# A change to a kernel

A Trainium2 kernel in raw Bass. Each change is traced through the code before it is run; then its result is given, and at the end why.

## The inputs

From the reference program:

~~~python
D_MODEL = 1024
BATCH = 1
SEQ = 256
DEPTH = 1
GRID_W = 64
CTX_LEN = 256
D_MIX = D_MODEL
HEAD_DIM = 64
RW_W = D_MIX // 4
RW_H = RW_W // HEAD_DIM
RW_DH = HEAD_DIM
RW_LW = 64
RW_LA = 64
RW_LG = 128
NA_W = D_MIX // 2
NA_H = NA_W // HEAD_DIM
NA_KR = 8
NA_KC = 16
SC_W = D_MIX - RW_W - NA_W
SC_K = 3
PEER_H = 8
PEER_NKEYS = 128
PEER_N = PEER_NKEYS * PEER_NKEYS
PEER_DQ = 256
PEER_TOPK = 16
PEER_CHUNK = 128
NORM_EPS = 1e-6
GN_EPS = 64e-5
NEG_INF = -1e30
IN_SPLITS = (RW_W, RW_W, RW_W, 2 * RW_LW, 2 * RW_LA, RW_LG, NA_W, NA_W, NA_W, SC_W, SC_W, SC_W)
D_IN = sum(IN_SPLITS)
DEPTH_2 = 4
N_MIXERS = 3
Q_BLK = 128
EPS = 1e-6
NEG = -1e30
FORCE = 1e4
NSA_HEADS = 16
NSA_DK = 64
NSA_KV = 4
NSA_REP = NSA_HEADS // NSA_KV
CMP_LEN = 32
CMP_STRIDE = 16
CMP_HID = 256
SEL_LEN = 64
SEL_TOPK = 16
WIN = 512
NSA_QW = NSA_HEADS * NSA_DK
NSA_KVW = NSA_KV * NSA_DK
NSA_IN = NSA_QW + 6 * NSA_KVW + 3 * NSA_HEADS
SB_HEADS = 16
SB_DH = D_MODEL // SB_HEADS
DIFF_HEADS = 8
D_FF = 2816
def setup_inputs(seed=0):
    out = dict(first_inputs(seed))
    for name, value in second_inputs(seed + 1).items():
        if name != "x":
            out[name + "_2"] = value
    return out
def setup_inputs(seed=0):
    import zlib
    import numpy as np
    out = dict(_drawn_inputs(seed))
    spreads = {}
    factors = {'norm1_g': 5.956,
     'norm2_g': 62.832,
     'rw_w_up': 61.401,
     'rw_a0': 64.0,
     'rw_k_k': 200.0,
     'rw_k_a': 64.0,
     'rw_lnx_g': 200.0,
     'na_rpb': 64.0,
     'diff_subln_g_2': 46.849,
     'rw_w0': 7.281,
     'rw_a_up': 3.614}
    for name, (base, spread) in spreads.items():
        noise = np.random.default_rng([zlib.crc32(name.encode()), seed]).standard_normal(out[name].shape)
        drawn = base * np.exp(spread * noise) if base else spread * noise
        out[name] = jnp.asarray(drawn.astype(out[name].dtype))
    for name, factor in factors.items():
        out[name] = (out[name] * factor).astype(out[name].dtype)
    return out
~~~

## The kernel

This version passes the check below. Parts that the changes do not touch are left out, as marked.

~~~python
from contextlib import ExitStack, contextmanager
import numpy as np
import concourse.bass as bass
from concourse import mybir
F32 = mybir.dt.float32
F32R = mybir.dt.float32r
U32 = mybir.dt.uint32
ALU = mybir.AluOpType
ACT = mybir.ActivationFunctionType
AX = mybir.AxisListType
P = 128
D = 1024
KD = D // P
T = 256
TT = T // P
DH = 64
WN = 256
# ... lines 18 to 30 left out
FF_ITEMS = 3 * FF_STEPS
MOD_COLS = 9 * D
MOD_ITEMS = MOD_COLS // (2 * P)
M_COLS = 2 * D
# ... lines 35 to 50 left out
        self.sem = sem
        self.base = 0
    def at(self, n):
        return self.base + n
    def passed(self, n):
        self.base += n
class Steps:
    def __init__(self, sem):
        self.sem = sem
        self.n = 0
        self.turns = 0
    def done(self, eng, ins):
        ins.then_inc(self.sem, 1)
        self.n += 1
        eng.wait_ge(self.sem, self.n + self.turns)
# ... lines 66 to 78 left out
class Core:
# ... lines 80 to 147 left out
    def split_lo(self, pool, n, turn=0):
        pool.wait_ge(self.hi_made, turn * W_SLOTS + (n - self.split_from + 1))
        pool.tensor_tensor(self.w_halves(n)[1], self.w_item(n), self.w_halves(n)[0],
                           ALU.subtract).then_inc(self.lo_made, 1)
    def split_wait(self, pe, n, turn=0):
        pe.wait_ge(self.lo_made, turn * W_SLOTS + (n - self.split_from + 1))
    def start_splits(self, ctx):
        self.w_hi, self.w_lo = (self.sb(ctx, name, [P, S_SLOTS, ITEM], F32R) for name in ("w_hi", "w_lo"))
        self.h_split = [self.sb(ctx, name, [P, KD, T], F32R) for name in ("h_hi", "h_lo")]
# ... lines 157 to 209 left out
                                        in1=core.norm_pre[:, layer, s, :], op0=ALU.add, op1=ALU.mult)
    return last
# ... lines 212 to 217 stand in the diff
        self.weight = 1.0 if post == 1 else 0.5
        if room is None:
            room = [core.sb(ctx, name, [P, n]) for name, n in (("tail_yg", TT * D), ("tail_whole", KD * T),
                                                               ("tail_junk", D))]
        yg, whole, self.junk = room
        self.yg = yg.rearrange("p (t n) -> p t n", t=TT)
        self.xn = self.yg
        self.whole = whole.rearrange("p (k n) -> p k n", k=KD)
# ... lines 226 to 228 left out
        names = ("y_ready", "yg_made", "squares_ready", "x_new", "xn_made", "turned_ready", "h_whole_made",
                 "roots_ready", "h_split_made")
        (self.y_ready, self.yg_made, self.squares, self.x_new, self.xn_made, self.turned,
         self.whole_made, self.roots, self.h_made) = [core.semaphore_of(n) for n in names]
        self.n_post = 2 * TT if post is not None else 0
    def post_square(self, act, t, half, n):
        core = self.core
        act.wait_ge(self.y_ready.sem, self.y_ready.at(2 * t + half + 1))
        square = self.ss[:, 0, t, half:half + 1]
        act.activation(self.junk[:, half * BANK:(half + 1) * BANK], core.y[:, 2 * t + half, :], ACT.Square,
                       scale=1.0 / 32, accum_out=square).then_inc(self.squares.sem, 1)
        act.wait_ge(self.squares.sem, self.squares.at(n))
# ... lines 241 to 246 left out
    def pre_square(self, act, t, n):
        core = self.core
        if self.n_post:
            act.wait_ge(self.x_new.sem, self.x_new.at(t + 1))
        act.activation(self.junk[:, 0:D], core.x[:, t, :], ACT.Square, scale=1.0 / 32,
                       accum_out=self.ss[:, 1, t, 0:1]).then_inc(self.squares.sem, 1)
        act.wait_ge(self.squares.sem, self.squares.at(n))
        act.activation(self.root[:, 1, t:t + 1], self.ss[:, 1, t, 0:1], ACT.Sqrt,
                       bias=core.eps[:, 0:1]).then_inc(self.roots.sem, 1)
    def scalar_apart(self, act):
        core = self.core
        per = 2 if self.pre is None else 3
        act.preload_act_table_set("sqrt_and_others")
        for t in range(TT):
            for half in range(2):
                self.post_square(act, t, half, per * t + half + 1)
            if self.pre is not None:
                if t == TT - 1:
                    core.split_hi(act, core.w_taken + LEAD - 1)
                self.pre_square(act, t, per * (t + 1))
        if self.pre is not None:
# ... lines 268 to 274 stand in the diff
            square = self.ss[:, 0, t, half:half + 1]
            act.activation(self.junk[:, half * BANK:(half + 1) * BANK], core.y[:, 2 * t + half, :], ACT.Square,
                           scale=1.0 / 32, accum_out=square).then_inc(self.squares.sem, 1)
            act.wait_ge(self.squares.sem, self.squares.at(i + 1))
# ... lines 279 to 285 left out
        if self.pre is None:
# ... lines 287 to 290 left out
    def modulate(self, act):
        core = self.core
        for k in range(KD):
# ... lines 294 to 300 stand in the diff
        core = self.core
        dve.wait_ge(self.roots.sem, self.roots.at(n))
        core.dve_steps.done(dve, dve.reciprocal(self.rate[:, 0, t:t + 1], self.root[:, 0, t:t + 1]))
        dve.scalar_tensor_tensor(out=core.x[:, t, :], in0=self.yg[:, t, :], scalar=self.rate[:, 0, t:t + 1],
                                 in1=core.x[:, t, :], op0=ALU.mult, op1=ALU.add).then_inc(self.x_new.sem, 1)
    def vector(self, dve):
        core = self.core
# ... lines 308 to 310 left out
        for i, (t, half) in enumerate(self.order if self.n_post else ()):
            part = slice(half * BANK, (half + 1) * BANK)
            dve.wait_ge(self.squares.sem, self.squares.at(i + 1))
# ... lines 314 to 320 left out
        if self.pre is None:
            return
        for t in range(TT):
            self.scale_rows(dve, t, (TT if self.n_post else 0) + t + 1)
        self.split_h(dve)
    def scale_rows(self, dve, t, n):
        core = self.core
        dve.wait_ge(self.roots.sem, self.roots.at(n))
        core.dve_steps.done(dve, dve.reciprocal(self.rate[:, 1, t:t + 1], self.root[:, 1, t:t + 1]))
        if self.n_post:
            dve.wait_ge(self.x_new.sem, self.x_new.at(t + 1))
        for half in range(2):
# ... lines 333 to 342 stand in the diff
    def vector_apart(self, dve):
        core = self.core
        per = 2 if self.pre is None else 3
        roots = 1 if self.pre is None else 2
        if core.gates_in.base:
# ... lines 348 to 368 stand in the diff
        row = core.ones_r[:, 0:1]
# ... lines 370 to 376 stand in the diff
        if self.n_post:
            pe.wait_ge(self.yg_made.sem, self.yg_made.at(1))
# ... lines 379 to 384 stand in the diff
                    pe.wait_ge(self.xn_made.sem, self.xn_made.at(2 * t + k // 4 + 1))
                last = pe.transpose(core.y[:, k // 2, (k % 2) * T + t * P:(k % 2) * T + (t + 1) * P],
                                    self.xn[:, t, k * P:(k + 1) * P], core.ident[:])
                if t == TT - 1 and k % 2:
# ... lines 389 to 396 stand in the diff
                for m in range(2):
                    last = in_three(pe, core.ps[:, u, m * T:(m + 1) * T],
                                    [w[:, k, m * P:(m + 1) * P] for w in core.w_halves(first + u)],
                                    [h[:, k, :] for h in core.h_split], k == 0 and m == 0,
# ... lines 401 to 403 left out
    def passed(self):
        n_pre = TT if self.pre is not None else 0
        self.y_ready.passed(self.n_post)
        self.yg_made.passed(self.n_post)
        self.squares.passed(self.n_post + n_pre)
# ... lines 409 to 416 stand in the diff
        splits = core.split_to(0, AHEAD)
        block = ctx.enter_context(core.nc.Block())
        @block.sync
        def _(sp):
# ... lines 421 to 426 stand in the diff
        @block.vector
        def _(dve):
            for n in splits[:LEAD]:
                core.split_lo(dve, n)
            tail.vector(dve)
        @block.tensor
        def _(pe):
            tail.tensor(pe)
    core.split_issued = splits.stop
    tail.passed()
FF_TURNS = (FF_STEPS - 3) // 2
MOD_SHARES = ((28, KD), (20, 2 * KD))
def ffn_stage(core, mod_part, post, pre):
# ... lines 440 to 442 left out
    first, a0 = core.w_taken, core.a_taken
    splits = core.split_to(FF_ITEMS, AHEAD)
    layer, part = mod_part or (0, 0)
    n_mod = MOD_ITEMS // 2 if mod_part is not None else 0
# ... lines 447 to 451 left out
    consts, gated = core.semaphore_of("mod_consts_in"), core.semaphore_of("mod_gated")
    turned, kept = core.semaphore_of("mod_turned"), core.semaphore_of("mod_kept")
# ... lines 454 to 461 left out
    with ExitStack() as ctx:
        act_g = core.sb(ctx, "act_g", [P, 2, 2 * T])
        hid = [core.sb(ctx, f"hid_{half}", [P, 2, 2, T], F32R) for half in ("hi", "lo")]
# ... lines 465 to 474 left out
        tail = Tail(core, ctx, post, pre, order, room)
        block = ctx.enter_context(nc.Block())
        @block.sync
        def _(sp):
# ... lines 479 to 502 left out
            sp.wait_ge(tail.yg_made.sem, tail.yg_made.at(tail.n_post))
# ... lines 504 to 511 left out
        def _(pe):
            def up(s, i=0):
                if s >= 2:
                    pe.wait_ge(hidden.sem, i * 2 + hidden.at(s - 1))
                for half, n in enumerate((gate_item(s), up_item(s))):
                    core.split_wait(pe, n, i)
# ... lines 518 to 532 left out
            def down(s, i=0):
                pe.wait_ge(hidden.sem, i * 2 + hidden.at(s + 1))
                core.split_wait(pe, down_item(s), i)
# ... lines 536 to 539 left out
            def last_downs(s):
                pe.wait_ge(hidden.sem, hidden.at(s + 1))
                core.split_wait(pe, down_item(s))
                for t in range(TT):
                    for half in range(2):
                        last = down_half(s, t, half)
                    if t == 0:
                        pe.wait_ge(hidden.sem, hidden.at(s + 2))
                        core.split_wait(pe, down_item(s + 1))
                    if t == TT - 1:
                        last.then_inc(w_used, 1)
                    for half in range(2):
                        down_half(s + 1, t, half).then_inc(tail.y_ready.sem, 1)
# ... lines 553 to 564 left out
            if n_mod:
                pe.wait_ge(gated.sem, gated.at(1))
                pe.transpose(core.ps[0:n_gates, 2, 0:P], gate_cols, core.ident[:]).then_inc(turned.sem, 1)
# ... lines 568 to 574 stand in the diff
                if s >= 2:
                    act.wait_ge(hidden.sem, i * 2 + hidden.at(s - 1))
                act.wait_ge(w_used, i * per_turn + gate_item(s) + 1)
# ... lines 578 to 596 left out
            for n in range(n + 1, splits.stop - (LEAD if pre is not None else 0)):
                core.split_hi(act, n)
            if n_mod:
# ... lines 600 to 605 stand in the diff
                dve.wait_ge(silus.sem, i * 2 + silus.at(s + 1))
                dve.wait_ge(w_used, i * per_turn + up_item(s) + 1)
                if s >= 2:
                    dve.wait_ge(w_used, i * per_turn + down_item(s - 2) + 1)
                whole = act_g[:, s % 2, :]
                hi, lo = (h[:, s % 2, :, :].rearrange("p m n -> p (m n)") for h in hid)
                core.dve_steps.done(dve, dve.tensor_tensor(whole, whole, core.ps[:, 2 * (s % 2) + 1, :], ALU.mult))
                core.dve_steps.done(dve, dve.tensor_copy(hi, whole))
                dve.tensor_tensor(lo, whole, hi, ALU.subtract).then_inc(hidden.sem, 1)
# ... lines 615 to 620 left out
            def finish_mods():
# ... lines 622 to 625 left out
                dve.tensor_tensor(gate_cols, gate_cols, posts[:], ALU.mult).then_inc(gated.sem, 1)
# ... lines 627 to 630 left out
            for s in range(FF_STEPS):
                while n <= (up_item(s) + 2):
                    core.split_lo(dve, n)
                    n += 1
                hide(s)
                while n < min(up_item(s + 1) + 2 if s < FF_STEPS - 1 else splits.stop, splits.stop - (LEAD if pre is not None else 0)):
# ... lines 637 to 653 left out
    core.split_issued = splits.stop
def projections(core, items, units, side=None, split=True, ahead=S_AHEAD, tables=(), led=0, consts=()):
# ... lines 656 to 661 left out
    splits = core.split_to(items, ahead) if split else range(0)
    inner = [u for u, (item, _, _, _) in enumerate(units) if last_of[item] != u]
    with nc.Block() as block:
        @block.sync
        def _(sp):
            for dst, src in tables:
                sp.dma_start(dst, core.io[src]).then_inc(core.semaphore_of("tables_in").sem, 16)
            for dst, src, landed in consts:
                sp.dma_start(dst, src).then_inc(landed.sem, 16)
            if side:
                side[0](sp, items)
            else:
                core.issue_w(sp, items)
        @block.tensor
        def _(pe):
            for u, (item, halves, source, _) in enumerate(units):
# ... lines 678 to 681 left out
                if split:
                    core.split_wait(pe, first + item)
# ... lines 684 to 697 left out
        def copy(eng, parity):
            ahead_of = splits if parity == 0 else range(0)
            for u, (item, _, _, out) in enumerate(units):
# ... lines 701 to 703 left out
                if u % by == parity:
                    if u in inner:
                        eng.wait_ge(ready.sem, ready.at(inner.index(u) + 1))
# ... lines 707 to 712 left out
        def _(act):
            copy(act, 0)
        @block.vector
        def _(dve):
            if side:
                side[1](dve)
            else:
                copy(dve, 1)
        @block.gpsimd
        def _(pool):
            if side:
                side[2](pool)
            for n in splits:
                core.split_lo(pool, n)
    core.split_issued = splits.stop if split else core.split_issued
# ... lines 728 to 730 left out
def across(core, src, item, out, scale=1.0):
# ... lines 732 to 735 left out
def along(core, src, item, out, cols=WN):
# ... lines 737 to 742 left out
    item, halves, _, _ = across(core, src, item, None)
# ... lines 744 to 755 left out
def out_projection(core, src, ahead=S_AHEAD, post=None, pre=None, room=None):
    nc = core.nc
    hi_made, lo_made = core.semaphore_of("o_hi_made"), core.semaphore_of("o_lo_made")
    hi, lo = core.h_split
    splits = core.split_to(D // WN, AHEAD if post is not None else ahead)
    first = core.w_taken
    items = D // WN
    with ExitStack() as ctx:
        tail = Tail(core, ctx, post, pre, [(t, half) for half in range(2) for t in range(TT)], room) if post is not None else None
        block = ctx.enter_context(nc.Block())
        @block.sync
        def _(sp):
            core.issue_w(sp, items)
        @block.tensor
        def _(pe):
            for n in range(items):
                core.split_wait(pe, first + n)
                halves = core.w_halves(first + n)
                for t in range(TT):
                    for k in range(KD):
                        if n == 0 and t == 0 and k % 2 == 0:
                            pe.wait_ge(lo_made.sem, lo_made.at(k // 2 + 1))
                        last = in_three(pe, core.y[:, 2 * t + n // 2, (n % 2) * WN:(n % 2 + 1) * WN],
                                        [h[:, k, t * P:(t + 1) * P] for h in core.h_split],
                                        [w[:, k, :] for w in halves], k == 0, k == KD - 1)
                    if tail and n % 2 and t < TT - 1:
                        last.then_inc(tail.y_ready.sem, 1)
                last.then_inc(core.w_used, 1)
                if tail and n % 2:
                    pe.wait_ge(core.w_used, first + n + 1)
                    pe.sem_inc(tail.y_ready.sem, 1)
            if tail:
                tail.tensor(pe)
        @block.scalar
# ... lines 790 to 795 stand in the diff
                tail.scalar(act)
        @block.vector
        def _(dve):
            for k in range(0, KD, 2):
                dve.wait_ge(hi_made.sem, hi_made.at(k // 2 + 1))
                dve.tensor_tensor(lo[:, k:k + 2, :], src[:, k:k + 2, :], hi[:, k:k + 2, :],
                                  ALU.subtract).then_inc(lo_made.sem, 1)
            if tail:
                for n in splits[:-1]:
                    core.split_lo(dve, n)
                tail.vector(dve)
        @block.gpsimd
        def _(pool):
            for n in () if tail else splits:
                core.split_lo(pool, n)
    hi_made.passed(KD // 2)
    lo_made.passed(KD // 2)
    if tail:
        tail.passed()
    core.split_issued = splits.stop
# ... lines 816 to 819 left out
def attention(core, ctx, mixer, split=True):
# ... lines 821 to 823 left out
    turned, copied = core.semaphore_of("at_turned"), core.semaphore_of("at_copied")
# ... lines 825 to 827 left out
    splits = core.split_to(0) if split else range(0)
    n_pairs, ways = mixer.pairs, mixer.value_ways
    with ExitStack() as inner:
# ... lines 831 to 834 left out
        block = inner.enter_context(nc.Block())
        @block.sync
        def _(sp):
            core.issue_w(sp, 0)
        @block.tensor
        def _(pe):
# ... lines 841 to 845 left out
            def turn(p):
# ... lines 847 to 854 left out
                mixer.turn(pe, p, L[:, p % L_BUFS, :]).then_inc(turned.sem, 1)
# ... lines 856 to 871 left out
        def _(pool):
            for n in splits:
                core.split_lo(pool, n)
            mixer.beside(pool)
        @block.scalar
        def _(act):
# ... lines 878 to 889 left out
            def copy(p):
                act.wait_ge(turned.sem, turned.at(p + 1))
# ... lines 892 to 910 left out
        def _(dve):
            def logit(p):
                dve.wait_ge(scored.sem, scored.at(2 * (p + 1)))
                if p >= L_BUFS:
                    dve.wait_ge(turned.sem, turned.at(p - L_BUFS + 1))
# ... lines 916 to 932 left out
    core.split_issued = splits.stop if split else core.split_issued
# ... lines 934 to 954 left out
    def at(self, p):
        pair, t = p // TT, p % TT
        return pair, t, slice(t * P, (t + 1) * P), causal(t)
# ... lines 958 to 980 left out
        self.core = core
# ... lines 982 to 1006 left out
        core = self.core
        pair, t, _, n = self.at(p)
        for half in range(2):
# ... lines 1010 to 1018 left out
        _, _, _, n = self.at(p)
        for half in range(2):
# ... lines 1021 to 1027 left out
        core = self.core
        pair, t, _, n = self.at(p)
# ... lines 1030 to 1034 left out
        for half in range(2):
# ... lines 1036 to 1040 left out
        core = self.core
        _, t, _, _ = self.at(p)
        for half in range(2):
# ... lines 1044 to 1051 left out
        core = self.core
        _, t, _, _ = self.at(p)
# ... lines 1054 to 1058 left out
        pair, t, _, _ = self.at(p)
# ... lines 1060 to 1072 left out
        pair, _, tok, _ = self.at(p)
# ... lines 1074 to 1081 left out
        self.core = core
# ... lines 1083 to 1110 left out
        h, _, tok, n = self.at(p)
# ... lines 1112 to 1114 left out
        core = self.core
        h, t, _, n = self.at(p)
        for half in range(2):
# ... lines 1118 to 1122 left out
        _, _, _, n = self.at(p)
        for half in range(2):
# ... lines 1125 to 1128 left out
        core = self.core
        _, _, _, n = self.at(p)
# ... lines 1131 to 1138 left out
        core = self.core
        _, t, _, _ = self.at(p)
# ... lines 1141 to 1144 left out
        _, _, _, n = self.at(p)
        return act.activation(pT[:, 0:n], self.core.ps[:, 4 + p % 2, 0:n], ACT.Copy)
    def value(self, pe, p, pT):
        h, t, _, _ = self.at(p)
# ... lines 1149 to 1153 left out
        h, t, _, _ = self.at(p)
# ... lines 1155 to 1163 left out
        self.core = core
# ... lines 1165 to 1170 left out
        self.before = core.sb(ctx, "before", [P, P])
        self.after = core.sb(ctx, "after", [P, P])
# ... lines 1173 to 1176 left out
        pair, _, tok, n = self.at(p)
# ... lines 1178 to 1180 left out
        _, _, _, n = self.at(p)
# ... lines 1182 to 1184 left out
        steps.done(act, act.activation(soft, soft, ACT.Exp, scale=-1.0))
        return act.activation(soft, soft, ACT.Ln, bias=1.0)
    def logits(self, dve, p, L, mx):
        core = self.core
        _, t, tok, n = self.at(p)
        soft, scan = self.soft[:, p % 2, :, 0:n], self.scan[:, :, 0:n]
        L = L.rearrange("p (a n) -> p a n", a=2)
        S = self.scores_of(p, n)
        steps = core.dve_steps
        steps.done(dve, dve.scalar_tensor_tensor(out=soft, in0=S, scalar=0.0, in1=soft, op0=ALU.max, op1=ALU.add))
        steps.done(dve, dve.tensor_tensor(soft[:, :, tok], soft[:, :, tok], spread(self.before[:], 2), ALU.mult))
        for half in range(2):
# ... lines 1197 to 1203 left out
        _, _, _, n = self.at(p)
        both = L.rearrange("p (a n) -> p a n", a=2)[:, :, 0:n]
        return act.activation(both, both, ACT.Exp)
    def turn(self, pe, p, L):
        core = self.core
        _, t, _, _ = self.at(p)
        for half in range(2):
# ... lines 1211 to 1216 left out
        _, _, _, n = self.at(p)
        return act.activation(pT[:, 0:2 * n], self.core.ps[:, 4 + p % 2, 0:2 * n], ACT.Copy)
    def value(self, pe, p, pT):
        pair, t, _, _ = self.at(p)
# ... lines 1221 to 1230 left out
        pair, _, tok, _ = self.at(p)
# ... lines 1232 to 1238 left out
        core.alibi = core.sb(ctx, "alibi", [P, NSA_HEADS, T])
# ... lines 1240 to 1267 left out
        block = ctx.enter_context(nc.Block())
        @block.sync
        def _(sp):
            core.issue_w(sp, 4)
# ... lines 1272 to 1294 left out
        def _(act):
            gate = n.gate[:]
            core.act_steps.done(act, act.activation(gate, gate, ACT.Sigmoid))
            for i in range(2):
                act.wait_ge(hid.sem, hid.at(i + 1))
                for m in range(2):
                    last = act.activation(hT[:, i, m, :], core.ps[:, 2 * i + m, 0:nb], ACT.Gelu_apprx_tanh)
                last.then_inc(act_h.sem, 1)
# ... lines 1303 to 1342 left out
        projections(core, 12, units, tables=[(n.before[:], "before"), (n.after[:], "after")], led=LEAD)
        attention(core, ctx, n)
        out_projection(core, n.oT, 1, 1, 2, [flat(n.qT), flat(n.kT), flat(n.v)])
def diff_stage(core, layer):
# ... lines 1347 to 1350 left out
    normed, turned = core.semaphore_of("diff_normed"), core.semaphore_of("diff_turned")
    with ExitStack() as ctx:
        n = Diff(core, ctx, lam_init)
        core.alibi = core.sb(ctx, "alibi", [P, NSA_HEADS, T])
# ... lines 1355 to 1359 left out
        projections(core, 12, units, tables=[(core.alibi[:], "alibi")], led=LEAD,
                    consts=[(n.lam_in[:].rearrange("p n d -> p (n d)"), lam_dram.partition_broadcast(P), consts),
                            (g[:], core.io["subln_g"].partition_broadcast(P), consts)])
        attention(core, ctx, n)
        oT = n.qT
        with ExitStack() as inner:
# ... lines 1366 to 1369 left out
            def _(dve):
                o4 = n.o[:].rearrange("p t (h e) -> p t h e", h=DIFF_HEADS)
                sq4 = sq[:].rearrange("p t (h e) -> p t h e", h=DIFF_HEADS)
                core.dve_steps.done(dve, dve.tensor_tensor(sq[:], n.o[:], n.o[:], ALU.mult))
                core.dve_steps.done(dve, dve.tensor_reduce(st[:, 0], sq4, AX.X, ALU.add))
                dve.tensor_scalar(st[:, 0], st[:, 0], 1.0 / P, EPS, ALU.mult, ALU.add).then_inc(ss.sem, 1)
                dve.wait_ge(roots.sem, roots.at(1))
                core.dve_steps.done(dve, dve.reciprocal(st[:, 1], st[:, 0]))
                for t in range(TT):
                    core.dve_steps.done(dve, dve.tensor_tensor(sq4[:, t], o4[:, t], wide(st[:, 1, t, :], P), ALU.mult))
                    gb = bass.AP(g[:].tensor, g[:].offset, [list(g[:].ap[0]), [0, DIFF_HEADS], list(g[:].ap[1])])
                    core.dve_steps.done(dve, dve.scalar_tensor_tensor(
                        out=sq4[:, t], in0=sq4[:, t], scalar=n.keep, in1=gb, op0=ALU.mult, op1=ALU.mult))
                    dve.sem_inc(normed.sem, 1)
            @block.scalar
            def _(act):
                act.wait_ge(ss.sem, ss.at(1))
                act.activation(st[:, 0], st[:, 0], ACT.Sqrt).then_inc(roots.sem, 1)
                for k in range(0, KD, 2):
                    act.wait_ge(turned.sem, turned.at(k // 2 + 1))
                    act.activation(oT[:, k:k + 2, :], core.ps[:, k // 2, :].rearrange("p (k n) -> p k n", k=2),
                                   ACT.Copy)
            @block.tensor
            def _(pe):
                pe.wait_ge(normed.sem, normed.at(TT))
                for k in range(KD):
                    for t in range(TT):
                        last = pe.transpose(core.ps[:, k // 2, (k % 2) * T + t * P:(k % 2) * T + (t + 1) * P],
                                            sq[:, t, k * P:(k + 1) * P], core.ident[:])
                    if k % 2:
                        last.then_inc(turned.sem, 1)
# ... lines 1401 to 1409 left out
        core.mod_cols = core.sb(ctx, "mod_cols", [P, 6 * KD])
        core.ones_r = core.sb(ctx, "ones_r", [P, P], F32R)
        core.cmp_bias = core.sb(ctx, "cmp_bias", [P, NSA_HEADS, TT, N_CMP])
        core.cmp_valid = core.sb(ctx, "cmp_valid", [P, TT, N_CMP])
# ... lines 1414 to 1416 left out
            def _(act):
                act.dma_start(core.cmp_bias[:], core.io["cmp_bias"]).then_inc(tables.sem, 16)
                act.dma_start(core.cmp_valid[:], core.io["cmp_valid"]).then_inc(tables.sem, 16)
            @block.vector
            def _(dve):
                ones = core.ones[:, 0:1]
                dve.tensor_copy(core.ones_r[:], bass.AP(ones.tensor, ones.offset, [list(ones.ap[0]), [0, P]]))
# ... lines 1424 to 1464 left out
    before = (np.arange(P)[None, :] < q).astype(np.float32)
    after = np.where(before > 0, np.float32(0.0), np.float32(NEG))
# ... lines 1467 to 1561 left out
def rw_tile_stage(core, rw, a, t, mods):
# ... lines 1563 to 1569 left out
    with ExitStack() as ctx:
# ... lines 1571 to 1579 left out
        block = ctx.enter_context(nc.Block())
# ... lines 1581 to 1608 left out
        def _(sp):
            core.issue_w(sp, TILE_ITEMS)
# ... lines 1611 to 1641 left out
        def _(dve):
# ... lines 1643 to 1692 left out
            for level in range(1, LEVELS):
# ... lines 1694 to 1698 left out
                for d in range(2):
                    dve.wait_ge(w["lvl_x"][d].sem, w["lvl_x"][d].at(2 * level))
                    if level + 1 < LEVELS:
                        both = late[:, d, 0:2 * RW_W]
                        dve.tensor_tensor(both, both, core.ps[:, 4 * d + 1, :], ALU.subtract).then_inc(
                            w["lvl_new"][d].sem, 1)
                    else:
                        dve.tensor_tensor(lvl(d, 1), lvl(d, 1), half(4 * d + 1, 1), ALU.subtract).then_inc(
# ... lines 1707 to 1846 left out
def rw_chain_stage(core, rw, m):
# ... lines 1848 to 1856 left out
    with nc.Block() as block:
        @block.sync
        def _(sp):
            core.issue_w(sp, 0)
            sp.wait_ge(kept_rows.sem, kept_rows.at(2))
            sp.dma_start(core.mod_rows[0:in_rest, :], m.turned[0:in_rest, 0, :]).then_inc(stored.sem, 16)
            sp.dma_start(core.mod_rows[in_rest:in_all, :], m.turned[0:in_all - in_rest, 1, :]).then_inc(stored.sem, 16)
            sp.wait_ge(stored.sem, stored.at(32))
            every = core.mod_rows.rearrange("(a c) p -> a (c p)", a=1)
            sp.dma_start(m.rows[:].rearrange("p v n -> p (v n)"),
                         every[:, 0:in_rest * P].partition_broadcast(P)).then_inc(rows_in.sem, 16)
            sp.dma_start(core.gates[:].rearrange("p v n -> p (v n)"),
                         every[:, in_rest * P:].partition_broadcast(P)).then_inc(rows_in.sem, 16)
        @block.scalar
        def _(act):
            act.wait_ge(chunks.sem, chunks.at(1))
            act.activation(m.turned[:, 0, :], core.y[0:in_rest, 0, 0:P], ACT.Copy).then_inc(kept_rows.sem, 1)
            act.activation(m.turned[0:in_all - in_rest, 1, :], core.y[0:in_all - in_rest, 0, P:2 * P],
                           ACT.Copy).then_inc(kept_rows.sem, 1)
# ... lines 1876 to 1921 left out
def rw_output_stage(core, rw, a, outT):
# ... lines 1923 to 1925 left out
    done, turned = core.semaphore_of("rw_done"), core.semaphore_of("rw_turned")
    consts = core.semaphore_of("rw_consts")
    g_up = rw.g_up
    with ExitStack() as ctx:
# ... lines 1930 to 1932 left out
        block = ctx.enter_context(nc.Block())
# ... lines 1934 to 1938 left out
        def _(act):
            act.activation(a.gT[:], a.gT[:], ACT.Sigmoid).then_inc(gate.sem, 1)
            act.wait_ge(var.sem, var.at(1))
            act.activation(st[:, 1, :], st[:, 1, :], ACT.Sqrt).then_inc(root.sem, 1)
            act.wait_ge(turned.sem, turned.at(1))
            act.activation(outT[:, 0:2, :], core.ps[:, 1, :].rearrange("p (k n) -> p k n", k=2), ACT.Copy)
        @block.tensor
        def _(pe):
            pe.wait_ge(gate.sem, gate.at(1))
            pe.wait_ge(consts.sem, consts.at(RW_CONSTS))
            for x in range(TT):
                last = pe.matmul(core.ps[:, 0, x * RW_W:(x + 1) * RW_W], a.gT[:, x * P:(x + 1) * P], g_up[:],
                                 start=True, stop=True)
            last.then_inc(gates.sem, 1)
            pe.wait_ge(done.sem, done.at(1))
            for k in range(2):
                for x in range(TT):
                    last = pe.transpose(core.ps[:, 1, k * T + x * P:k * T + (x + 1) * P],
                                        rw.y[:, x, k * P:(k + 1) * P], core.ident[:])
            last.then_inc(turned.sem, 1)
# ... lines 1959 to 1992 left out
def opening_stage(core, m, cond_rows, hT, hcT, xn, xc, rows, loads):
# ... lines 1994 to 1999 left out
    turned, kept = core.semaphore_of("open_turned"), core.semaphore_of("open_kept")
# ... lines 2001 to 2003 left out
    with ExitStack() as ctx:
# ... lines 2005 to 2009 left out
        block = ctx.enter_context(nc.Block())
        @block.sync
        def _(sp):
            sp.dma_start(cond[:], core.io["cond1_in"]).then_inc(cond_in.sem, 16)
            sp.dma_start(core.x[:], core.io["x_in"]).then_inc(x_in.sem, 16)
            sp.dma_start(core.ident[:], core.io["ident"]).then_inc(ident_in.sem, 16)
            core.issue_a(sp, 2)
            sp.dma_start(xc, core.io["ctx_in"]).then_inc(ctx_in.sem, 16)
            core.issue_a(sp, 2)
            sp.dma_start(g[:], core.io["norm1_g"]).then_inc(consts.sem, 16)
            sp.dma_start(bias[:], core.io["mod_bias1"][:, 0:2 * KD]).then_inc(consts.sem, 16)
            sp.dma_start(core.cond[:], core.io["cond2_in"]).then_inc(rows_in.sem, 16)
            core.issue_a(sp, MOD1_FIRST - A_SLOTS)
            for row, name in zip(cond_rows, ("cond1_row", "cond2_row")):
                sp.dma_start(row[:], core.io[name].partition_broadcast(P)).then_inc(rows_in.sem, 16)
            core.issue_w(sp, 0)
            loads(sp)
        @block.scalar
        def _(act):
# ... lines 2029 to 2033 left out
            for k in range(0, KD, 2):
                act.wait_ge(turned.sem, turned.at(k // 2 + 1))
# ... lines 2036 to 2049 left out
        def _(dve):
            dve.memset(core.eps[:], EPS)
            steps.done(dve, dve.memset(core.ones[:], 1.0))
            for w, (src, landed) in enumerate(((core.x, x_in), (xc, ctx_in))):
# ... lines 2054 to 2065 left out
                if w == 0:
                    dve.wait_ge(turned.sem, turned.at(KD // 2))
# ... lines 2068 to 2079 left out
            dve.wait_ge(turned.sem, turned.at(KD))
# ... lines 2081 to 2084 left out
        def _(pe):
            def turns(w, src):
                pe.wait_ge(scaled.sem, scaled.at(TT * (w + 1)))
                for k in range(KD):
# ... lines 2089 to 2093 left out
                    if k % 2:
                        last.then_inc(turned.sem, 1)
# ... lines 2096 to 2112 left out
    core.retire(x_in=16, ctx_in=16, ident_in=16, cond_in=16, mod1_consts=32, cond_rows_in=48, cond_made=1,
                open_means=2, open_roots=2, open_scaled=2 * TT, open_turned=KD, open_kept=KD // 2,
                open_rows_out=2, open_cols_in=1, open_shaped=1)
# ... lines 2116 to 2146 left out
    projections(core, PROJ1, units, side, split=False)
# ... lines 2148 to 2153 left out
        self.core, self.a, self.outT = core, a, outT
# ... lines 2155 to 2161 left out
        done = self.core.pool_steps.done
# ... lines 2163 to 2175 left out
        pair, _, tok, _ = self.at(p)
# ... lines 2177 to 2179 left out
        pair, t, _, _ = self.at(p)
        for half in range(2):
# ... lines 2182 to 2190 left out
        for half in range(2):
# ... lines 2192 to 2196 left out
        both = L.rearrange("p (a n) -> p a n", a=2)
        return dve.tensor_tensor(both, both, wide(sums[:, 0:2], 2 * T), ALU.mult)
    def turn(self, pe, p, L):
        core = self.core
        for half in range(2):
# ... lines 2202 to 2208 left out
        pair, _, _, _ = self.at(p)
# ... lines 2210 to 2219 left out
        pair, _, tok, _ = self.at(p)
# ... lines 2221 to 2223 left out
    for half in range(P // GRID):
        part = slice(half * GRID, (half + 1) * GRID)
# ... lines 2226 to 2236 left out
        attention(core, ctx, Neighbours(core, ctx, a, outT), split=False)
# ... lines 2238 to 2242 left out
        m.turned = core.sb(ctx, "mod_turned", [4 * KD, 2, P])
        with nc.Block() as block:
            @block.sync
            def _(sp):
                sp.wait_ge(consts.sem, consts.at(RW_CONSTS))
            @block.scalar
            def _(act):
                act.activation(a.waT[:, 0, :], a.waT[:, 0, :], ACT.Tanh)
            @block.vector
            def _(dve):
                dve.memset(rw.state[:, 0, :, :], 0.0)
# ... lines 2254 to 2257 left out
    core.retire(rw_consts=RW_CONSTS)
def mixed_stage(core, m):
    nc = core.nc
    mean, rows_in = core.semaphore_of("mix_mean"), core.semaphore_of("mod_rows_in")
    root, rows, turned = core.semaphore_of("mix_root"), core.semaphore_of("mix_rows"), core.semaphore_of("mix_turned")
    with ExitStack() as ctx:
        t_sb = core.sb(ctx, "gated", [P, TT, D])
        ss = core.sb(ctx, "ss1", [P, TT])
        block = ctx.enter_context(nc.Block())
# ... lines 2267 to 2287 left out
        def _(act):
            act.wait_ge(mean.sem, mean.at(1))
            act.activation(ss[:], ss[:], ACT.Sqrt).then_inc(root.sem, 1)
            for k in range(0, KD, 2):
                act.wait_ge(turned.sem, turned.at(k // 2 + 1))
                act.activation(core.hT[:, k:k + 2, :], core.ps[:, k // 2, :].rearrange("p (k n) -> p k n", k=2),
                               ACT.Copy)
        @block.tensor
        def _(pe):
            pe.wait_ge(rows.sem, rows.at(TT))
            for k in range(KD):
                for t in range(TT):
                    last = pe.transpose(core.ps[:, k // 2, (k % 2) * T + t * P:(k % 2) * T + (t + 1) * P],
                                        core.h2[:, t, k * P:(k + 1) * P], core.ident[:])
                if k % 2:
                    last.then_inc(turned.sem, 1)
# ... lines 2304 to 2323 left out
def peer_stage(core, m):
# ... lines 2325 to 2336 left out
    with ExitStack() as ctx:
# ... lines 2338 to 2359 left out
        block = ctx.enter_context(nc.Block())
# ... lines 2361 to 2363 left out
        def _(sp):
            sp.dma_start(keys[:], core.io["peer_keys"]).then_inc(keys_in.sem, 16)
            sp.dma_start(count[:], core.io["count16"]).then_inc(keys_in.sem, 16)
            sp.dma_start(core.final_g[:], core.io["final_g"].partition_broadcast(P)).then_inc(final_in.sem, 16)
            core.issue_w(sp, PEER_H - W_SLOTS)
            for slot in range(G_SLOTS):
                sp.wait_ge(landed[slot].sem, landed[slot].at(16 * EXPERTS // G_SLOTS))
            core.issue_w(sp, W_SLOTS)
        @block.gpsimd
        def _(pool):
            for n in range(EXPERTS):
                slot = n % G_SLOTS
                if n % UNIT == 0:
                    pool.wait_ge(listed.sem, listed.at(n // UNIT + 1))
                if n >= G_SLOTS:
                    used = (n - G_SLOTS) // PER_BATCH + 1
                    by = pe_freed if slot % PER_BATCH else dve_freed
                    pool.wait_ge(by.sem, by.at(used))
                at = n % UNIT
                pool.indirect_dma_start(rows[:, slot, :], None, core.io["experts"],
                                        bass.IndirectOffsetOnAxis(ap=idx[:, n // UNIT, at:at + 1], axis=0)).then_inc(
                                            landed[slot].sem, 16)
# ... lines 2386 to 2456 left out
        def _(dve):
            def choose(h):
# ... lines 2459 to 2497 left out
                dve.tensor_tensor(g, best[:], wide(best[:, :, 0], PEER_TOP), ALU.subtract).then_inc(shifted.sem, 1)
# ... lines 2499 to 2599 left out
        self.core, self.m = core, m
        self.last_item = core.w_taken + RW_ITEMS
    def finish(self, dve):
        core, m, cols = self.core, self.m, self.cols
        done, consts = core.dve_steps.done, core.semaphore_of("mod1_late_consts")
# ... lines 2605 to 2617 left out
        core.hT = core.sb(ctx, "hT", [P, KD, T])
# ... lines 2619 to 2671 left out
        core.h2 = core.sb(ctx, "h2", [P, TT, D])
        core.final_g = core.sb(ctx, "final_g", [P, D])
# ... lines 2674 to 2676 left out
def first_layout(a):
# ... lines 2678 to 2683 left out
    turned = np.concatenate([a["ada_w"][0].T[M_COLS:], a["ada_w_2"][0].T])
# ... lines 2685 to 2698 left out
        before = (s > t) if d else (s < t)
        cums[:, d, 0] = ((before | (s == t)) & same) * np.float32(LOG_DECAY)
        cums[:, d, 1] = (before & same) * np.float32(LOG_DECAY)
        before = (row > col) if d else (row < col)
# ... lines 2703 to 2738 left out
        block = ctx.enter_context(nc.Block())
        @block.sync
        def _(sp):
            core.issue_w(sp, 0)
        @block.scalar
        def _(act):
            act.wait_ge(mean.sem, mean.at(1))
            act.activation(ss[:], ss[:], ACT.Sqrt).then_inc(root.sem, 1)
        @block.vector
        def _(dve):
            for t in range(TT):
                core.dve_steps.done(dve, dve.tensor_tensor_reduce(
                    junk[:, t, :], core.x[:, t, :], core.x[:, t, :], 1.0, 0.0, ALU.mult, ALU.add, ss[:, t:t + 1]))
            dve.tensor_scalar(ss[:], ss[:], 1.0 / D, EPS, ALU.mult, ALU.add).then_inc(mean.sem, 1)
            dve.wait_ge(root.sem, root.at(1))
            core.dve_steps.done(dve, dve.reciprocal(ss[:], ss[:]))
            dve.wait_ge(loaded.sem, loaded.at(16))
            for t in range(TT):
                dve.scalar_tensor_tensor(out=core.x[:, t, :], in0=core.x[:, t, :], scalar=ss[:, t:t + 1],
                                         in1=g[:], op0=ALU.mult, op1=ALU.mult)
# ... lines 2759 to 2765 left out
        def _(sp):
            sp.dma_start(out.rearrange("a (t p) d -> p (a t) d", p=P), core.x[:]).then_inc(stored.sem, 16)
            sp.wait_ge(stored.sem, 16)
# ... lines 2769 to 2811 left out
~~~

## The check

Each version is built for the chip and then run in the instruction-level simulator with its race detector on. The run must end, and the outputs must be finite and agree with the reference within bounds. A version can fail by a data race, a semaphore race, a deadlock, NaN or inf, wrong values, a read of memory that it has not written, or a refusal by the build. The simulator fills memory that was never written with NaN and refuses most reads of bytes that still belong to an earlier tile.

## Change 1, to the kernel above

~~~diff
--- before.py
+++ after.py
@@ -212,6 +212,7 @@
 LEAD = 2
 AHEAD = LEAD + 1
 WARM = 20
+FIRST_CHUNKS = [(0, 1), (1, 2)] + [(k, k + 2) for k in range(2, KD, 2)]
 class Tail:
     def __init__(self, core, ctx, post, pre, order, room=None):
         self.core, self.post, self.pre, self.order = core, post, pre, order
@@ -268,7 +269,6 @@
             self.modulate(act)
     def scalar(self, act):
         core = self.core
-        act.preload_act_table_set("sqrt_and_others")
         seen = [0] * TT
         for i, (t, half) in enumerate(self.order if self.n_post else ()):
             act.wait_ge(self.y_ready.sem, self.y_ready.at(i + 1))
@@ -294,7 +294,7 @@
             act.wait_ge(self.turned.sem, self.turned.at(k // 2 + 1))
             last = act.activation(self.whole[:, k, :], core.y[:, k // 2, (k % 2) * T:(k % 2 + 1) * T], ACT.Identity,
                                   scale=core.gain[:, self.pre, k:k + 1], bias=core.shift[:, self.pre, k:k + 1])
-            if k % 2:
+            if k + 1 in [stop for _, stop in FIRST_CHUNKS]:
                 last.then_inc(self.whole_made.sem, 1)
         core.split_hi(act, core.w_taken + LEAD)
     def x_of(self, dve, t, n):
@@ -333,10 +333,9 @@
             part = slice(half * BANK, (half + 1) * BANK)
             dve.tensor_scalar(self.xn[:, t, part], core.x[:, t, part], self.rate[:, 1, t:t + 1], None,
                               ALU.mult).then_inc(self.xn_made.sem, 1)
-    def gated(self, dve, t, half, n):
+    def gated(self, dve, t, half):
         core = self.core
         part = slice(half * BANK, (half + 1) * BANK)
-        dve.wait_ge(self.squares.sem, self.squares.at(n))
         dve.scalar_tensor_tensor(out=self.yg[:, t, part], in0=core.y[:, 2 * t + half, :], scalar=self.weight,
                                  in1=core.gates[:, self.post, part], op0=ALU.mult,
                                  op1=ALU.mult).then_inc(self.yg_made.sem, 1)
@@ -348,21 +347,26 @@
             dve.wait_ge(core.gates_in.sem, core.gates_in.base)
         for t in range(TT):
             for half in range(2):
-                self.gated(dve, t, half, per * t + half + 1)
+                if t < TT - 1:
+                    dve.wait_ge(self.squares.sem, self.squares.at(per * t + half + 1))
+                else:
+                    dve.wait_ge(self.y_ready.sem, self.y_ready.at(2 * t + half + 1))
+                self.gated(dve, t, half)
             dve.wait_ge(self.yg_made.sem, self.yg_made.at(2 * t + 2))
             self.x_of(dve, t, roots * t + 1)
-            if self.pre is not None:
-                self.scale_rows(dve, t, 2 * t + 2)
+            if t == TT - 1 and self.pre is not None:
+                for x in range(TT):
+                    self.scale_rows(dve, x, 2 * x + 2)
         if self.pre is not None:
-            core.split_lo(dve, core.w_taken + LEAD - 1)
             self.split_h(dve)
     def split_h(self, dve):
         core, done = self.core, self.core.dve_steps.done
-        for k in range(0, KD, 2):
-            dve.wait_ge(self.whole_made.sem, self.whole_made.at(k // 2 + 1))
-            hi, lo = (part[:, k:k + 2, :] for part in core.h_split)
-            done(dve, dve.tensor_copy(hi, self.whole[:, k:k + 2, :]))
-            dve.tensor_tensor(lo, self.whole[:, k:k + 2, :], hi, ALU.subtract).then_inc(self.h_made.sem, 1)
+        for n, (k, stop) in enumerate(FIRST_CHUNKS):
+            dve.wait_ge(self.whole_made.sem, self.whole_made.at(n + 1))
+            hi, lo = (part[:, k:stop, :] for part in core.h_split)
+            done(dve, dve.tensor_copy(hi, self.whole[:, k:stop, :]))
+            dve.tensor_tensor(lo, self.whole[:, k:stop, :], hi, ALU.subtract).then_inc(self.h_made.sem, 1)
+        core.split_wait(dve, core.w_taken + LEAD - 1)
         core.split_lo(dve, core.w_taken + LEAD)
     def warm(self, pe, n):
         core = self.core
@@ -370,7 +374,7 @@
         for _ in range(n):
             pe.matmul(core.y[:, 0, :], core.ones_r[:], bass.AP(row.tensor, row.offset, [list(row.ap[0]), [0, BANK]]),
                       start=True, stop=True)
-    def tensor(self, pe, warm=WARM):
+    def tensor(self, pe, warm=WARM, squares=0):
         core = self.core
         if self.pre is None:
             return
@@ -379,6 +383,8 @@
         self.warm(pe, warm)
         if self.n_post:
             pe.wait_ge(self.yg_made.sem, self.yg_made.at(self.n_post))
+        if squares:
+            pe.wait_ge(self.squares.sem, self.squares.at(squares))
         for t in range(TT):
             for k in range(KD):
                 if k % 4 == 0:
@@ -389,8 +395,8 @@
                     last.then_inc(self.turned.sem, 1)
         first = core.w_taken
         for k in range(KD):
-            if k % 2 == 0:
-                pe.wait_ge(self.h_made.sem, self.h_made.at(k // 2 + 1))
+            if k in [start for start, _ in FIRST_CHUNKS]:
+                pe.wait_ge(self.h_made.sem, self.h_made.at([start for start, _ in FIRST_CHUNKS].index(k) + 1))
             for u in range(LEAD):
                 if k == 0:
                     core.split_wait(pe, first + u)
@@ -409,8 +415,9 @@
         self.x_new.passed(TT if self.n_post else 0)
         self.roots.passed((TT if self.n_post else 0) + n_pre)
         self.xn_made.passed(2 * n_pre)
-        for x in (self.turned, self.whole_made, self.h_made):
-            x.passed(KD // 2 if n_pre else 0)
+        self.turned.passed(KD // 2 if n_pre else 0)
+        for x in (self.whole_made, self.h_made):
+            x.passed(len(FIRST_CHUNKS) if n_pre else 0)
 def pre_stage(core, pre):
     with ExitStack() as ctx:
         tail = Tail(core, ctx, None, pre, ())
@@ -421,6 +428,7 @@
             core.issue_w(sp, 0)
         @block.scalar
         def _(act):
+            act.preload_act_table_set("sqrt_and_others")
             for n in splits[:LEAD]:
                 core.split_hi(act, n)
             tail.scalar(act)
@@ -568,7 +576,7 @@
             last_downs(FF_STEPS - 2)
             pe.wait_ge(tail.y_ready.sem, tail.y_ready.at(2 * TT))
             pe.sem_inc(w_used, 1)
-            tail.tensor(pe, WARM // 2)
+            tail.tensor(pe, WARM // 2, 3 * TT - 1)
         @block.scalar
         def _(act):
             def silu(s, i=0):
@@ -600,6 +608,10 @@
                 act.wait_ge(turned.sem, turned.at(1))
                 act.activation(gate_rows[:], core.ps[0:n_gates, 2, 0:P], ACT.Copy).then_inc(kept.sem, 1)
             tail.scalar_apart(act)
+        @block.gpsimd
+        def _(pool):
+            if pre is not None:
+                core.split_lo(pool, splits.stop - LEAD)
         @block.vector
         def _(dve):
             def hide(s, i=0):
@@ -790,6 +802,8 @@
         def _(act):
             for k in range(0, KD, 2):
                 act.activation(hi[:, k:k + 2, :], src[:, k:k + 2, :], ACT.Copy).then_inc(hi_made.sem, 1)
+            if tail:
+                act.preload_act_table_set("sqrt_and_others")
             for n in splits[:-1] if tail else splits:
                 core.split_hi(act, n)
             if tail:
~~~

### Trace

**Step 1. The hunks, in order.**
1. Adds `FIRST_CHUNKS` = [(0,1),(1,2),(2,4),(4,6),(6,8)], five chunks.
2. `Tail.scalar` loses its table preload.
3. `modulate`: `whole_made` rises at k+1 in {1,2,4,6,8}.
4. `gated` loses its wait on `squares`. It reads PSUM `core.y[:, 2t+half, :]`.
5. `vector_apart`: t=0 waits on `squares`, t=1 waits on `y_ready`. Both `scale_rows` now come after `x_of(1)`; only `scale_rows(0)` moves. The `split_lo` of item `w_taken+LEAD-1` is removed. `split_h` runs over five chunks and gains a `split_wait` on `lo_made`.
6. `tensor` gains the argument `squares`.
7. TensorE waits on `squares.at(squares)` before the transposes.
8. TensorE waits on `h_made` at the chunk starts.
9. `passed`: `whole_made` and `h_made` advance by 5, `turned` by 4.
10. `pre_stage`: the preload is placed at the head of the ScalarE block.
11. `ffn_stage` passes `squares = 3*TT-1 = 5`.
12. `ffn_stage`: a new GpSimd block runs `split_lo(pool, splits.stop - LEAD)`.
13. `out_projection`: the preload is placed after the `hi` copies.

**Step 2. Chunk counts (hunks 1, 3, 5, 8, 9).** `modulate` increments `whole_made` at k = 0, 1, 3, 5, 7, which gives values 1 to 5. `split_h` chunk n waits `whole_made.at(n+1)`. Chunk (0,1) needs k=0, chunk (1,2) needs k=1, chunk (2,4) needs k=3, and chunk (6,8) needs k=7. Each matches its increment. TensorE waits `h_made.at(1..5)` at k = 0, 1, 2, 4, 6, and chunk (2,4) covers k=2 and k=3. `passed` adds 5 to both semaphores. `turned` still rises at odd k, four times. The counts agree.

**Step 3. Preloads (hunks 2, 10, 13).** The printed callers of `tail.scalar` are `pre_stage` and `out_projection`, and both now preload earlier. Between the preload and the roots stand `split_hi` calls, whose body is left out. The Trainium skill ("ScalarE: Activation LUTs") says cheap functions such as copy and identity sit in every set. No wait was attached to the removed line, so no ordering is lost.

**Step 4. The moved `split_lo` (hunks 5, 12).** The removed call handled item `core.w_taken + LEAD - 1`, and `split_h` handles `core.w_taken + LEAD`. The printed loops in `ffn_stage` stop at `splits.stop - LEAD` when `pre` is set. Two items therefore remain, `stop-2` and `stop-1`. With W as `core.w_taken` at the tail, these are W+1 and W+2, so `splits.stop - LEAD` = W+1. The GpSimd call takes the same item as the removed VectorE call.

Can `lo_made` rise out of order now that two engines increment it?
- GpSimd waits on `hi_made` for item W+1. ScalarE makes that item in `scalar_apart` at `t == TT-1`, after `post_square(1,1)`, which waits `y_ready.at(4)`.
- `y_ready` reaches 4 only after `last_downs`, which waits `hidden.at(s+2)`, the last `hide`.
- Whether VectorE's `split_lo` of item W precedes that last `hide` depends on lines 637 to 653, which are left out. The printed condition `s < FF_STEPS - 1 else splits.stop` lets item W be split after the last `hide`. A semaphore race between W on VectorE and W+1 on GpSimd is therefore possible, but it is not shown.
- Item W+2 is held back by the new `split_wait(dve, W+1)`.

GpSimd's operands `w_hi` and `w_lo` are SBUF tensors by `start_splits`, and `projections` already prints `split_lo(pool, n)`. The definition of `w_item` is left out.

**Step 5. ScalarE in `scalar_apart`, with pre set (per = 3).**
- t=0: `post_square(0,0)` waits y_ready 1, reads bank `y[:,0,:]`, and `squares` becomes 1. `post_square(0,1)` waits y_ready 2, reads `y[:,1,:]`, and `squares` becomes 2. `pre_square(0)` waits `x_new.at(1)` and `squares` becomes 3.
- t=1: `post_square(1,0)` runs `act.wait_ge(self.y_ready.sem, self.y_ready.at(3))`, reads `core.y[:, 2, :]`, and `squares` becomes 4. `post_square(1,1)` waits y_ready 4, reads `core.y[:, 3, :]`, and `squares` becomes 5. `pre_square(1)` makes it 6.

With pre absent (per = 2), t=1 gives the values 3 and 4 on the same banks.

**Step 6. VectorE in `vector_apart`.** `core.y` is written by `pe.matmul` and `pe.transpose`, so it is PSUM. Each `y[:, i, :]` is `BANK` wide, and two of them make D = 1024 fp32, so each is 512 fp32, one bank.
- t=0: VectorE waits `squares.at(1)` and `squares.at(2)` before reading banks 0 and 1. ScalarE has finished with each bank by then.
- t=1, half 0: VectorE runs `dve.wait_ge(self.y_ready.sem, self.y_ready.at(3))`, then `gated` reads `core.y[:, 2, :]` on all 128 partitions.
- t=1, half 1: VectorE waits y_ready 4, then reads `core.y[:, 3, :]`.

Is anything left to order these reads against ScalarE's reads of the same banks?
- Before its t=1 reads, VectorE last waited on `roots.at(1)` in `x_of(0)`. That root covers ScalarE's t=0 work only.
- Before `post_square(1,0)`, ScalarE last waited on another engine at `x_new.at(1)` and `y_ready.at(3)`. `x_new` is raised by VectorE's `x_of(0)`, which comes before `gated(1,0)`.
- ScalarE has no printed wait on `yg_made`. Lines 241 to 246, the end of `post_square`, are left out, but they run after the Square they follow.

Both engines are released by the same TensorE increment and read bank 2, then bank 3, with no edge between them. The old wait `squares.at(per*t+half+1)`, values 4 and 5, was that edge. The Trainium skill ("PSUM — Partial Sum Buffer") states that two different engines on one bank and quadrant at once collide, reads against reads included, and that a ScalarE read with a VectorE read raised the error in every measured run. This is an unordered pair of accesses to one PSUM bank, and it is present in every `ffn_stage`.

**Step 7. The new TensorE wait (hunks 7, 11).** The transposes write `y[:, k//2, ...]`, banks 0 to 3. `yg_made.at(4)` no longer implies that ScalarE has finished with banks 2 and 3, so `squares.at(5)` restores that: value 5 is `post_square(1,1)`. With pre absent, `tensor` returns before the wait, so the value 5 is never awaited where only 4 increments occur. `warm` writes bank 0 after `yg_made.at(1)`, which follows `squares.at(1)`. TensorE is thus protected against ScalarE, but this wait does nothing for the pair in step 6.

**Step 8. The reordered `scale_rows`.** Can the later position deadlock?
- VectorE's `x_of(1)` waits `roots.at(3)`.
- ScalarE gives root 2 in `pre_square(0)`, which needs `x_new` 1, already raised. Root 3 needs only `y_ready`.
- `pre_square(1)` needs `x_new` 2 from `x_of(1)` and gives root 4.
- `scale_rows(0)` waits root 2 and `scale_rows(1)` waits root 4.

No cycle forms. `xn` aliases `yg`. `scale_rows(x)` waits `x_new.at(x+1)`, the completion of the read of `yg[:, x]`, before it overwrites that row. `xn_made` rises 1, 2 for t=0 and 3, 4 for t=1, as TensorE expects.

**Step 9. Weighing.** The chunk counts, the preloads, the TensorE wait and the reordered rows all close. The order of `lo_made` increments between VectorE and GpSimd stays open on left-out lines and is only possible. The missing order between ScalarE's Square and VectorE's `gated` on banks 2 and 3 of `core.y` follows from printed lines and holds on every schedule. It comes at `y_ready` 3, before GpSimd's increment, which needs `y_ready` 4. The forecast is a PSUM bank conflict, reported as a data race in the first `ffn_stage` tail.

Verdict before the run: it fails with a data race (chance of passing: 17 in 100).

### Result

The version failed with a data race.

~~~text
PsumBankConflict: PSUM bank conflict (core 0): Activation READ(ps) and the earlier DVE READ(ps) both use PSUM bank 6, partitions 0-31, and nothing orders them: the earlier instruction is DVE instruction #1998 and engine Activation is only synchronized with DVE instructions through #1997.
Prior Instruction I-10528 : DVE TensorScalarPtr wait:S[y_ready]>=3 out=[dt.float32@a_ring_144_set+1024:[[8192, 128], [1, 512]]] in=[dt.float32@ps_set+3072:[[4096, 128], [1, 512]], 0.5, dt.float32@gates_12_set:[[3072, 128], [1, 512]]] op0=AluOpType.mult reverse0=False op1=AluOpType.mult reverse1=False apply_transpose=False is_tensor_scalar_addr=False is_scalar_tensor_tensor=True is_tensor_tensor_scan=False negate_second_output=False  update:S[yg_made]++1
Current Instruction I-10266 : ACT Activation wait:S[y_ready]>=3 out=[dt.float32@act_g_141_set:[[1024, 128], [1, 512]], dt.float32@tail_ss_149_set+2:[[8, 128], [1, 1]]] in=[dt.float32@ps_set+3072:[[4096, 128], [1, 512]], 0, 0.03125, 0] func=ActivationFunctionType.Square  update:S[squares_ready]++1
~~~

## Trying a fix

Step 6 found this: on bank 6, `core.y[:, 2, :]`, DVE #1998 and the Square both wait only `y_ready` 3. ACT knows DVE through #1997. The Square must wait for `yg_made` 3, likewise 4 for bank 7; restoring VectorE's `squares` wait would undo the intended early read.

~~~diff
--- before.py
+++ after.py
@@ -236,4 +236,6 @@
         core = self.core
         act.wait_ge(self.y_ready.sem, self.y_ready.at(2 * t + half + 1))
+        if t == TT - 1:
+            act.wait_ge(self.yg_made.sem, self.yg_made.at(2 * t + half + 1))
         square = self.ss[:, 0, t, half:half + 1]
         act.activation(self.junk[:, half * BANK:(half + 1) * BANK], core.y[:, 2 * t + half, :], ACT.Square,
~~~

`yg_made` 3 and 4 put each Square after VectorE's read of its bank. `gated(1, half)` needs only `y_ready` and earlier roots, so no cycle forms. `yg_made` 4 also follows VectorE's `split_lo` of item W, which likely precedes `vector_apart`, so GpSimd's `lo_made` increment, held by the later `hi_made`, should be ordered too. Left-out split lines and the GpSimd call remain the main risk. Chance of passing: 85 in 100.

The patched version passed the check.

The pass confirms that putting ScalarE's t=1 Squares after `yg_made` 3 and 4 removes the conflict; it was not run on a chip. The patch cures the fault and keeps VectorE's early read. It gives up ScalarE's t=1 Square running ahead of `gated` on its bank. The forecast's "needs only `y_ready` and earlier roots" omits `gates_in` and the t=0 `squares` waits, which come earlier. Its `lo_made` order rested on left-out lines.

## Why change 1 failed

The rule comes from the Trainium skill ("PSUM — Partial Sum Buffer"): two engines may not use one bank and quadrant at once, even when both only read.

The same two reads stand in the kernel before the change, ordered by `dve.wait_ge(self.squares.sem, self.squares.at(n))` in `gated`: the Square raised `squares` itself, so VectorE read each bank second.

By that page a chip is harmed too: overlapping reads raise status 1004 and mostly return wrong data (not run).

The trace in hindsight. Step 6 decided it, and it holds. The trace's bank 2 of `core.y` is the message's PSUM bank 6, which also confirms the width of 512.

Step 4's doubt over `lo_made`, repeated in step 9, missed an edge: ScalarE reaches `split_hi` of item W+1 only after `pre_square(0)` has waited `x_new.at(1)`, which VectorE raises in `x_of(0)`. If `vector_apart` is called after the loop over `s`, in the left-out lines, that comes after VectorE's `split_lo` of item W, so GpSimd's increment was ordered behind it even before the patch. The match of `splits.stop - LEAD` with W+1 rested on left-out lines. The patched version keeps the GpSimd `split_lo` and drew no semaphore race; that settles the check only, not the chip.

Step 3 rested on the unseen body of `split_hi`. The root numbering in steps 6 and 8 rested on the unseen end of `post_square`. The conflict on `core.y[:, 3, :]` was not shown by a run of its own; the patch guards that bank as well.

To carry over. When a wait on another reader's semaphore is replaced by a wait on the producer's, check whether two engines can now access the same PSUM bank and quadrant, even only to read, with nothing ordering them. Guarding the later TensorE write does not order the two readers.
